# A change to a kernel

A Trainium2 kernel in raw Bass. Each change is traced through the code before it is run; then its result is given, and at the end why.

## The inputs

From the reference program:

~~~python
D_MODEL = 1024
BATCH = 1
SEQ = 2048
DEPTH = 2
GRID_W = 64
CTX_LEN = 256
D_MIX = 1024
FOUR_GROUPS = 4
FOUR_DIM = 64
D_FOUR = FOUR_GROUPS * FOUR_DIM
NA_HEADS = 6
NA_HEAD_DIM = 64
D_NA = NA_HEADS * NA_HEAD_DIM
NA_KH = 8
NA_KW = 16
GLA_HEADS = 4
GLA_DK = 48
GLA_DV = 96
D_GLA_K = GLA_HEADS * GLA_DK
D_GLA_V = GLA_HEADS * GLA_DV
GLA_RANK = 16
GLA_TAU = 16.0
GLA_CHUNK = 64
ROPE_BASE = 10000.0
EPS = 1e-6
IN_SIZES = (D_FOUR, D_FOUR, D_NA, D_NA, D_NA, D_NA, D_GLA_K, D_GLA_K, D_GLA_V, D_GLA_V, GLA_RANK, GLA_RANK)
D_IN = sum(IN_SIZES)
IN_SPLITS = tuple(int(s) for s in np.cumsum(IN_SIZES)[:-1])
_first_inputs = first_inputs
_narrow_inputs = first_inputs
DEPTH_2 = 1
N_HEADS = 8
HEAD_DIM = 64
ATTN_WIDTH = N_HEADS * HEAD_DIM
DILATIONS = ((128, 1), (512, 4), (2048, 16))
BLK = 128
ROPE_THETA = 10000.0
GMLP_GROUPS = 4
GMLP_WIDTH = D_MODEL // 2
GMLP_GROUP_DIM = GMLP_WIDTH // GMLP_GROUPS
CHUNK = 128
IN_COLS = 4 * ATTN_WIDTH + 3 * GMLP_WIDTH
def setup_inputs(seed=0):
    out = dict(first_inputs(seed))
    for name, value in second_inputs(seed + 1).items():
        if name != "x":
            out[name + "_2"] = value
    return out
def setup_inputs(seed=0):
    import zlib
    import numpy as np
    out = dict(_drawn_inputs(seed))
    spreads = {}
    factors = {'ctx': 3.016,
     'q_norm_2': 8.0,
     'k_norm_2': 8.0,
     'ln_v_g_2': 5.587,
     'ln_v_b_2': 6.109,
     'b_spatial_2': 2.918,
     'g_ple_2': 2.861,
     'b_ple_gate_2': 2.991}
    for name, (base, spread) in spreads.items():
        noise = np.random.default_rng([zlib.crc32(name.encode()), seed]).standard_normal(out[name].shape)
        drawn = base * np.exp(spread * noise) if base else spread * noise
        out[name] = __import__('jax').numpy.asarray(drawn.astype(out[name].dtype))
    for name, factor in factors.items():
        out[name] = (out[name] * factor).astype(out[name].dtype)
    return out
~~~

## The kernel

This version passes the check below. Parts that the changes do not touch are left out, as marked.

~~~python
import math
import numpy as np
import concourse.bass as bass
from concourse import mybir
from contextlib import contextmanager
F32 = mybir.dt.float32
F32R = mybir.dt.float32r
I32 = mybir.dt.int32
ALU = mybir.AluOpType
ACT = mybir.ActivationFunctionType
AX = mybir.AxisListType
D = 1024
KC = D // 128
LX, LC = 2048, 256
LT = LX + LC
NT = LT // 128
NX = LX // 128
DEPTH = 2
EPS = 1e-6
D_FOUR, D_NA, D_GK, D_GV = 256, 384, 192, 384
NA_H, NA_D = 6, 64
GRID = 64
ROWS = LX // GRID
KH, KW = 8, 16
GH, GDK, GDV, RANK, CH = 4, 48, 96, 16, 64
NCH = LT // CH
CM = 12
TM = 1024 + D_NA + D_GV
HB, HD = 8, 64
WB = 3584
N1, N2 = 128, 16
ORW = 512 + 2 * HB
NEGBIG = -1e30
LOWEST = -3e38
HIGHEST = 3e38
class Phase:
    def __init__(self, nc, name):
        self.nc, self.name = nc, name
    def sb(self, name, shape, dt=F32):
        return self.nc.alloc_sbuf_tensor(f"{self.name}_{name}", list(shape), dt)
    def ps(self, name, shape=(128, 512)):
        return self.nc.alloc_psum_tensor(f"{self.name}_{name}", list(shape), F32)
    def sem(self, name):
        return self.nc.alloc_semaphore(f"{self.name}_{name}")
# ... lines 45 to 115 left out
                    nc.vector.tensor_tensor(keep["scale"][:, :, s], tp[:, 16 + s:32:2], nw[:, :], ALU.mult)
def norm_transpose(P, nc, src, hT, ident, eps, groups, scale_of, shift_of, pre=None):
# ... lines 118 to 135 left out
    rows = lambda g, n: src(g).rearrange("(t p) d -> p t d", p=128)[:, 4 * (g % 4):4 * (g % 4) + n, :]
    with nc.Block() as block:
# ... lines 138 to 148 left out
        def _(pool):
            for g in range(G + 1):
                if pre and g < G:
                    n = groups[g]
                    pool.wait_ge(pre_ok, g + 1)
                    pool.dma_start(rows(g, n), xb[g % 3][:, 0:n, :]).then_inc(pre_out, 16)
# ... lines 155 to 162 left out
        def act_evac(act, g):
            n = groups[g]
            for k in range(1, KC, 2):
                act.wait_ge(tp_ok, KC * g + k + 1)
                lo_taken(act, g, k)
                act.activation(tm[k % 4][:, 0:128 * n], tp[k % 4][:, 0:128 * n], ACT.Identity,
                               scale=scale_of(k, g), bias=shift_of(k, g))
                act.drain().then_inc(ev_act, 1)
                act.activation(hT.hi[:, k, 512 * g:512 * g + 128 * n], tm[k % 4][:, 0:128 * n], ACT.Copy).then_inc(hi_ok[1], 1)
        @block.scalar
        def _(act):
            for g, n in enumerate(groups):
                for s in range(stats):
# ... lines 176 to 182 left out
                    act.activation(ss[:, g % 2, 4:4 + n], ss[:, g % 2, 0:n], ACT.Sqrt,
                                   scale=1.0 / D, bias=eps[:, 0:1]).then_inc(ss_ok, 1)
# ... lines 185 to 240 left out
def project_cm(P, nc, hT, w, dst, ends):
    NC = len(ends)
    blocks = [(c, a, min(a + 512, e)) for c, e in enumerate(ends) for a in range(0, e, 512)]
    first = [min(n for n, x in enumerate(blocks) if x[0] == c) for c in range(NC)] + [len(blocks)]
# ... lines 245 to 253 left out
    with nc.Block() as block:
        @block.sync
        def _(sp):
# ... lines 257 to 261 left out
            for c in range(NC):
                if c + 1 < NC:
                    load(c + 1)
                sp.wait_ge(ev_dve, evens(first[c + 1]))
                sp.wait_ge(ev_act, odds(first[c + 1]))
# ... lines 267 to 280 left out
        def _(dve):
            def split(c):
                dve.wait_ge(w_in[c % 2], 16 * (c // 2 + 1))
                if c >= 2:
                    dve.wait_ge(mm_ok, first[c - 1])
# ... lines 286 to 298 left out
        def _(act):
            for n, (c, a, b) in enumerate(blocks):
                if n % 2:
# ... lines 302 to 304 left out
                    act.activation(zo[c % 2][:, a:b], acc[n % 6][:, 0:b - a], ACT.Copy).then_inc(ev_act, 1)
def project_tm(P, nc, hT, w, dst, widths, funcs, tiles, heads=None):
# ... lines 307 to 406 left out
class Neighbourhood:
    def __init__(self, P, last):
        self.last = last
# ... lines 410 to 435 left out
    def scale(self, nc, pool):
# ... lines 437 to 440 left out
    def bias(self, nc, dve):
# ... lines 442 to 453 left out
def fourier_phase(nc, l, io, keep, na):
    with phase(nc, f"four{l}") as P:
# ... lines 456 to 466 left out
        fx_in, w_in, d1_in, d2_in, w2_mm, w2_ok, ab_mm, ab_dve, ab_act, y_mm, y_ev, o_mm, o_ev = [P.sem(s) for s in (
# ... lines 468 to 476 left out
        with nc.Block() as block:
# ... lines 478 to 496 left out
            def _(pool):
                na.clear(nc, pool)
                na.scale(nc, pool)
                for n in range(NO):
                    pool.wait_ge(o_ev, n + 1)
# ... lines 502 to 510 left out
            def _(pe):
# ... lines 512 to 539 left out
                for n in range(NO):
                    if n >= 2:
                        pe.wait_ge(o_ev, n - 1)
# ... lines 543 to 555 left out
            def _(dve):
# ... lines 557 to 563 left out
                for n in range(NO):
# ... lines 565 to 567 left out
                    nc.vector.tensor_copy(fo[n % 3][:, :], acc[n % 2][:, 0:256]).then_inc(o_ev, 1)
            @block.scalar
            def _(act):
                for t in range(1, NAB, 2):
                    act.wait_ge(ab_mm, t + 1)
                    act.activation(ab[:, t, :], acc[3][:, :], ACT.Copy).then_inc(ab_act, 1)
                for t in range(N2):
# ... lines 575 to 577 left out
                    act.activation(yo[t % 4][:, :], acc[4 + t % 2][:, :], ACT.Copy).then_inc(y_ev, 1)
def neighbourhood_phase(nc, l, io, keep, na):
    with phase(nc, f"na{l}") as P:
        q, kk, t2, ti = na.q, na.kk, na.t2, na.ti
        v = P.sb("v", [128, NT, D_NA])
        s_sb = [P.sb(f"s{j}", [128, 832]) for j in range(3)]
        pt = [P.sb(f"pt{j}", [128, 7, 128]) for j in range(2)]
# ... lines 585 to 590 left out
        (v_in, s_mm, m_ok, e_ok, ta_mm, tb_mm, ta_ev, tb_ev, pv_mm, o_ev) = [P.sem(s) for s in (
# ... lines 592 to 601 left out
        NU = len(units)
# ... lines 603 to 610 left out
        with nc.Block() as block:
            @block.sync
            def _(sp):
                sp.dma_start(v[:, :, :], io["ztm"][:, 1024:1024 + D_NA].rearrange("(t p) c -> p t c", p=128)).then_inc(v_in, 16)
                for i, t in enumerate(tiles):
                    sp.wait_ge(o_ev, i + 1)
# ... lines 617 to 620 left out
            def _(pe):
                def score_pair(p):
                    i, c = units[2 * p][0], units[2 * p][1] // 2
                    tok, w0, nr, _, _ = tiles[i]
                    if p >= 1:
                        pe.wait_ge(m_ok, 2 * p)
# ... lines 627 to 632 left out
                    last.then_inc(s_mm, 1)
                def transposes(n):
                    i, h = units[n]
                    pe.wait_ge(e_ok, n + 1)
                    ks = key_tiles(i)
                    if n >= 1:
                        pe.wait_ge(ta_ev, n)
                    local = [x for x in ks if x[0] == 0]
                    for _, j, nk, c0, _ in local:
                        last = nc.tensor.transpose(tpa[0:nk, j * 128:(j + 1) * 128], s_sb[n % 3][:, c0:c0 + nk], keep["ident"][:, :])
                    (last if local else pe.drain()).then_inc(ta_mm, 1)
                    if n >= 1:
                        pe.wait_ge(tb_ev, n)
                    for bk, j, nk, c0, _ in ks:
                        if bk == 1:
                            last = nc.tensor.transpose(tpb[0:nk, j * 128:(j + 1) * 128], s_sb[n % 3][:, c0:c0 + nk], keep["ident"][:, :])
                    last.then_inc(tb_mm, 1)
                def values(n):
                    i, h = units[n]
                    pe.wait_ge(ta_ev, n + 1)
                    pe.wait_ge(tb_ev, n + 1)
                    if h == 0 and i >= 2:
                        pe.wait_ge(o_ev, i - 1)
                    ks = key_tiles(i)
                    for m, (bk, j, nk, _, vt) in enumerate(ks):
                        last = nc.tensor.matmul(ops[i % 2][:, h * 64:(h + 1) * 64], pt[n % 2][0:nk, 4 * bk + j, :],
                                                v[0:nk, vt, h * 64:(h + 1) * 64], start=(m == 0), stop=(m == len(ks) - 1))
                    last.then_inc(pv_mm, 1)
# ... lines 661 to 672 left out
            def _(dve):
                def softmax_max(n):
# ... lines 675 to 677 left out
                    dve.wait_ge(s_mm, n // 2 + 1)
                    if n >= 3:
                        dve.wait_ge(tb_mm, n - 2)
                    ps, ss, m = sp_ps[h % 2], s_sb[n % 3], st[:, i % 2, h, :]
                    if inner:
                        nc.vector.tensor_tensor_reduce(out=ss[:, 0:wl + 256], in0=ps[:, 0:wl + 256], in1=ti[:, h, :], scale=-1.0,
                                                       scalar=HIGHEST, op0=ALU.add, op1=ALU.min, accum_out=m[:, 1:2]).then_inc(m_ok, 1)
                        return
                    if nr:
                        bias = t2[:, h, b0:b0 + nr, :].rearrange("p r c -> p (r c)")
# ... lines 688 to 690 left out
                    nc.vector.tensor_scalar(ss[:, wl:wl + 256], ps[:, wl:wl + 256], -1.0, m[:, 0:1] if nr else HIGHEST,
                                            ALU.mult, ALU.min, accum_out=m[:, 1:2]).then_inc(m_ok, 1)
                def probs_out(n):
                    i, h = units[n]
                    dve.wait_ge(ta_mm, n + 1)
                    if n >= 2:
                        dve.wait_ge(pv_mm, n - 1)
                    if tiles[i][2]:
                        nc.vector.tensor_copy(pt[n % 2][:, 0:4, :], tpa[:, :].rearrange("p (a b) -> p a b", b=128)).then_inc(ta_ev, 1)
                    else:
                        dve.drain().then_inc(ta_ev, 1)
                def out(i):
                    dve.wait_ge(pv_mm, NA_H * (i + 1))
                    dve.wait_ge(e_ok, NA_H * (i + 1))
# ... lines 705 to 708 left out
                    nc.vector.tensor_tensor(o[i % 2][:, :].rearrange("p (h d) -> p h d", d=64),
                                            ops[i % 2][:, 0:D_NA].rearrange("p (h d) -> p h d", d=64),
                                            rd[:, i % 2, :, None].to_broadcast([128, NA_H, 64]), ALU.mult).then_inc(o_ev, 1)
# ... lines 712 to 721 left out
            def _(act):
                def exps(n):
                    i, h = units[n]
                    w = tiles[i][2] * GRID + 256
                    act.wait_ge(m_ok, n + 1)
                    if h == 0 and i >= 2:
                        act.wait_ge(o_ev, i - 1)
                    m = st[:, i % 2, h, :]
                    act.activation(s_sb[n % 3][:, 0:w], s_sb[n % 3][:, 0:w], ACT.Exp, scale=-1.0, bias=m[:, 1:2],
                                   accum_out=m[:, 3:4]).then_inc(e_ok, 1)
                exps(0)
                for n in range(NU):
# ... lines 734 to 736 left out
                    if n >= 2:
                        act.wait_ge(pv_mm, n - 1)
# ... lines 739 to 743 left out
def gla_phase(nc, l, io, keep):
# ... lines 745 to 751 left out
    with phase(nc, f"gla{l}") as P:
# ... lines 753 to 768 left out
        S = P.sb("S", [128, 2, NCH, GDV])
# ... lines 770 to 779 left out
        NB = len(batches)
# ... lines 781 to 793 left out
        with nc.Block() as block:
            @block.sync
            def _(sp):
# ... lines 797 to 803 left out
                for dst, src in ((mask[:, :, :], io["gla_mask"]), (start[:, :], io["chunk_start"]),
# ... lines 805 to 807 left out
                    sp.dma_start(dst, src).then_inc(m["cst_in"], 16)
                for hh in range(2):
# ... lines 810 to 816 left out
                    c0 = 1024 + D_NA + hh * 2 * GDV
                    sp.dma_start(v[:, :, :], io["ztm"][:, c0:c0 + 2 * GDV].rearrange("(t p) c -> p t c", p=128)).then_inc(m["v_in"], 16)
# ... lines 819 to 823 left out
            def _(pe):
# ... lines 825 to 835 left out
                for hh in range(2):
# ... lines 837 to 873 left out
                    for i, steps in enumerate(batches):
                        if i >= 2:
                            pe.wait_ge(m["s_ok"], hh * NB + i - 1)
# ... lines 877 to 885 left out
                    pe.wait_ge(m["s_ok"], (hh + 1) * NB)
# ... lines 887 to 889 left out
                    for n in range(NO):
# ... lines 891 to 896 left out
                        for h in range(2):
# ... lines 898 to 900 left out
                            for cc in range(2):
                                for d in range(2):
                                    c = 2 * n + cc
                                    last = nc.tensor.matmul(ops[g % 2][h][64 * cc:64 * cc + 64, 0:GDV],
                                                            qd[d][64 * h:64 * h + 64, c * 64:(c + 1) * 64],
                                                            S[64 * h:64 * h + 64, d, c, :], start=False, stop=(d == 1),
                                                            skip_group_check=True)
                        last.then_inc(m["o_mm"], 1)
            @block.vector
            def _(dve):
# ... lines 911 to 913 left out
                for hh in range(2):
# ... lines 915 to 957 left out
                    for i, steps in enumerate(batches):
                        dve.wait_ge(m["u_mm"], hh * NB + i + 1)
# ... lines 960 to 967 left out
                    for n in range(NO):
# ... lines 969 to 976 left out
                        nc.vector.tensor_tensor(asum[g % 2][:, :, :], at[:, :, 0, :], at[:, :, 1, :], ALU.add).then_inc(m["a_ok"], 1)
                        dve.drain()
            @block.scalar
            def _(act):
                for hh in range(2):
                    for d in range(2):
# ... lines 983 to 991 left out
                        act.activation(t1[d][:, :], t1[d][:, :], ACT.Ln, bias=1.0).then_inc(m["ln_ok"], 1)
                    if hh:
                        act.wait_ge(m["o_mm"], NO)
                    for d in range(2):
# ... lines 996 to 999 left out
                        act.activation(qd[d][:, 0:LQ], b[d][:, 0:LQ], ACT.Exp, scale=1.0 / 16).then_inc(m["exp_q"], 1)
                        act.wait_ge(m["end_ok"], r + 1)
                        act.activation(t1[d][:, :], t1[d][:, :], ACT.Exp, scale=1.0 / 16).then_inc(m["exp_e"], 1)
                        act.activation(kd[d][:, 0:LQ], b[d][:, 0:LQ], ACT.Exp, scale=-1.0 / 16).then_inc(m["exp_k"], 1)
                    for d in range(2):
                        r = 2 * hh + d
                        for g in range(KG):
                            act.wait_ge(m["kt_mm"], KG * r + g + 1)
                            n = len(group(g))
                            act.activation(kt[d][:, 4 * g:4 * g + n, :],
                                           turn(d, g)[:, 0:128 * n].rearrange("p (a b) -> p a b", b=128), ACT.Copy).then_inc(m["kt_act"], 1)
# ... lines 1011 to 1018 left out
def out_phase(nc, l, io, keep):
# ... lines 1020 to 1022 left out
    with phase(nc, f"out{l}") as P:
# ... lines 1024 to 1036 left out
        w_in, ss_ok, sr_ok, m_ok, t_mm, t_dve, t_act, y_mm, y_ok, x_ok = [P.sem(s) for s in (
# ... lines 1038 to 1040 left out
        ld = [P.sem(f"ld{j}") for j in range(2)]
        xl = [P.sem(f"xl{j}") for j in range(3)]
        xo = [P.sem(f"xo{j}") for j in range(3)]
        with nc.Block() as block:
            @block.sync
            def _(sp):
# ... lines 1047 to 1050 left out
                for t in range(NO):
                    rows = slice(t * 128, (t + 1) * 128)
                    if t >= 2:
                        sp.wait_ge(m_ok, t - 1)
                        sp.wait_ge(t_mm, t - 1)
                    sp.dma_start(mx[t % 2][:, :], io["mix"][rows, :]).then_inc(ld[t % 2], 16)
                    sp.dma_start(gt[t % 2][:, :], io["ztm"][rows, 0:D]).then_inc(ld[t % 2], 16)
# ... lines 1058 to 1074 left out
            def _(dve):
                def mixed(t):
                    j = t % 2
                    g = mx[j][:, 640:1024].rearrange("p (h d) -> p h d", d=GDV)
                    dve.wait_ge(ld[j], 32 * (t // 2 + 1))
                    nc.vector.tensor_tensor(sq[:, :, :], g, g, ALU.mult)
                    dve.drain()
                    nc.vector.tensor_reduce(ss[:, j, 0, :], sq[:, :, :], AX.X, ALU.add).then_inc(ss_ok, 1)
# ... lines 1083 to 1090 left out
                    nc.vector.tensor_tensor(g, g, sq[:, :, :], ALU.mult).then_inc(m_ok, 1)
                def taken(t):
                    j = t % 2
                    dve.wait_ge(t_mm, t + 1)
                    if t >= 2:
                        dve.wait_ge(y_mm, t - 1)
                    for i in range(2):
                        if i:
                            dve.wait_ge(t_act, t + 1)
                        src = tp[j][i][:, :].rearrange("p (a b) -> p a b", b=128)
                        hi = mT[j].hi[:, 4 * i:4 * i + 4, :]
                        if i == 0:
                            nc.vector.tensor_copy(hi, src)
                            dve.drain()
                        last = nc.vector.tensor_tensor(mT[j].lo[:, 4 * i:4 * i + 4, :], src, hi.bitcast(F32), ALU.subtract)
                    last.then_inc(t_dve, 1)
                def residual(t):
                    j = t % 2
                    dve.wait_ge(y_mm, t + 1)
                    s = 0 if t < NX else 1
# ... lines 1111 to 1114 left out
                    nc.vector.tensor_tensor(x[t % 3][:, :], x[t % 3][:, :], y[:, :], ALU.add).then_inc(x_ok, 1)
# ... lines 1116 to 1121 left out
                for t in range(NO):
                    taken(t)
# ... lines 1124 to 1129 left out
            def _(act):
                def root(t):
                    act.wait_ge(ss_ok, t + 1)
                    act.activation(ss[:, t % 2, 1, :], ss[:, t % 2, 0, :], ACT.Sqrt, scale=1.0 / GDV, bias=keep["eps"][:, 0:1]).then_inc(sr_ok, 1)
                root(0)
                for k in range(KC):
                    act.wait_ge(raw_in[k], 16)
                    act.activation(w.hi[:, k, :], raw[k][:, :], ACT.Copy).then_inc(w_hi, 1)
                for t in range(NO):
                    act.wait_ge(t_mm, t + 1)
                    if t >= 2:
                        act.wait_ge(y_mm, t - 1)
                    act.activation(mT[t % 2].hi[:, 4:8, :], tp[t % 2][1][:, :].rearrange("p (a b) -> p a b", b=128), ACT.Copy).then_inc(t_act, 1)
# ... lines 1143 to 1145 left out
            def _(pe):
                def transposes(t):
                    pe.wait_ge(m_ok, t + 1)
                    if t >= 2:
                        pe.wait_ge(t_dve, t - 1)
                    for k in range(KC):
                        last = nc.tensor.transpose(tp[t % 2][k // 4][:, (k % 4) * 128:(k % 4 + 1) * 128],
                                                   mx[t % 2][:, k * 128:(k + 1) * 128], keep["ident"][:, :])
                    last.then_inc(t_mm, 1)
# ... lines 1155 to 1167 left out
class HeadNormRope:
    def __init__(self, P, nc, io, keep):
        self.nc, self.io, self.keep = nc, io, keep
        self.pos_i = P.sb("pos", [128, NX], I32)
        self.pos_f = P.sb("posf", [128, NX])
        self.inv = P.sb("inv", [128, 32])
        self.ang = P.sb("ang", [128, NX, 32])
        self.trn = P.sb("trn", [128, NX, 32])
        self.sc = P.sb("sc", [128, 2, NX, 32])
# ... lines 1177 to 1185 left out
    def load(self, sp):
        io = self.io
        for dst, src in ((self.pos_i[:, :], io["positions"]), (self.inv[:, :], bcast_rows(io["inv_freq"], 32)),
                         (self.wqk[:, 0, :], bcast_rows(io["q_norm"], HD)), (self.wqk[:, 1, :], bcast_rows(io["k_norm"], HD))):
            sp.dma_start(dst, src).then_inc(self.cst_in, 16)
# ... lines 1191 to 1194 left out
    def tables_dve(self, dve):
# ... lines 1196 to 1207 left out
        nc.vector.tensor_tensor(ang[:, :, :], self.pos_f[:, :, None].to_broadcast([128, NX, 32]),
                                self.inv[:, None, :].to_broadcast([128, NX, 32]), ALU.mult)
        dve.drain()
        for w, (turn, add) in enumerate(((0.25, math.pi / 2), (0.0, 0.0))):
            if w:
                dve.wait_ge(self.sc_ok, 1)
            nc.vector.tensor_scalar(trn[:, :, :], ang[:, :, :], 1 / TWO_PI, turn, ALU.mult, ALU.add)
            dve.drain()
            nc.vector.tensor_scalar(trn[:, :, :], trn[:, :, :], MAGIC, None, ALU.add)
# ... lines 1217 to 1220 left out
            nc.vector.scalar_tensor_tensor(whole, trn[:, :, :], -C1, ang[:, :, :], ALU.mult, ALU.add)
            dve.drain()
            nc.vector.scalar_tensor_tensor(whole, trn[:, :, :], -C2, whole, ALU.mult, ALU.add)
            dve.drain()
            nc.vector.scalar_tensor_tensor(whole, trn[:, :, :], -C3, whole, ALU.mult, ALU.add)
            dve.drain()
            nc.vector.tensor_scalar(whole, whole, add, LIM, ALU.add, ALU.min)
# ... lines 1228 to 1231 left out
    def act(self, act, u, bank):
# ... lines 1233 to 1237 left out
        act.activation(self.ss[:, j, 1, :], self.ss[:, j, 0, :], ACT.Sqrt, scale=1.0 / HD,
                       bias=self.keep["eps"][:, 0:1]).then_inc(self.sr_ok, 1)
    def dve(self, dve, u, bank, out, bank_read, stored, stores):
        nc, j = self.nc, u % 2
        x, t, w = self.x[j], u % NX, u // NX
# ... lines 1243 to 1248 left out
        nc.vector.tensor_reduce(self.ss[:, j, 0, :], self.sq[j][:, :, :], AX.X, ALU.add).then_inc(self.ss_ok, 1)
# ... lines 1250 to 1262 left out
    def pool(self, pool, u, out, stored, stores):
        nc, x, t = self.nc, self.x[u % 2], u % NX
# ... lines 1265 to 1272 left out
        nc.gpsimd.tensor_tensor(y[:, :, 32:64], self.pp[:, 0, :, :], self.pp[:, 1, :, :], ALU.add).then_inc(self.y_pool, 1)
# ... lines 1274 to 1279 left out
        self.wo = Split(P.sb, "wo", [128, KC, D])
        self.raw_in = [P.sem(f"raw_in{j}") for j in range(2)]
        self.hi_ok, self.lo_ok, self.plain_in = P.sem("hi_ok"), P.sem("lo_ok"), P.sem("plain_in")
    def load(self, sp, io, raw, k):
        if k >= 2:
            sp.wait_ge(self.lo_ok, k - 1)
        sp.dma_start(raw[k % 2][:, :], io["w_out2"][k * 128:(k + 1) * 128, :]).then_inc(self.raw_in[k % 2], 16)
    def plain(self, P):
        self.wg = P.sb("wg", [128, KC, D])
        self.wp = P.sb("wp", [128, 2, D])
    def load_plain(self, sp, io):
        sp.dma_start(self.wg[:, :, :], io["w_ple_gate"].rearrange("(k p) n -> p k n", p=128)).then_inc(self.plain_in, 16)
        sp.dma_start(self.wp[:, :, :], io["w_ple_proj"].rearrange("(k p) n -> p k n", p=128)).then_inc(self.plain_in, 16)
    def split(self, nc, pool, raw, k):
        pool.wait_ge(self.raw_in[k % 2], 16 * (k // 2 + 1))
        nc.gpsimd.tensor_copy(self.wo.hi[:, k, :], raw[k % 2][:, :]).then_inc(self.hi_ok, 1)
        pool.wait_ge(self.hi_ok, k + 1)
        nc.gpsimd.tensor_tensor(self.wo.lo[:, k, :], raw[k % 2][:, :], self.wo.hi[:, k, :].bitcast(F32), ALU.subtract).then_inc(self.lo_ok, 1)
def branch_phase(nc, io, keep, fw):
    blocks = []
    for br, r in enumerate((1, 4, 16)):
        for c in range(r):
# ... lines 1302 to 1324 stand in the diff
        x = [P.sb(f"x{j}", [128, D]) for j in range(3)]
# ... lines 1326 to 1339 stand in the diff
        def rows(name, n):
            br, r, c, b = blocks[n]
            base = io["z2"] if name == "z2" else io["branch"][br]
            return base.rearrange("(n r) c -> r n c", r=r)[c, b * 128:(b + 1) * 128, :]
        def halves(n):
            return (0, 1) if blocks[n][3] else (1,)
        def tokens(n, b0, nb):
            _, r, c, b = blocks[n]
            return slice(c + r * 128 * (b + b0), c + r * (128 * (b + b0 + nb) - 1) + 1, r)
        with nc.Block() as block:
            @block.sync
            def _(sp):
# ... lines 1352 to 1369 stand in the diff
                        fw.load(sp, io, raw, n // 4)
                    sp.wait_ge(o_ev, n + 1)
                    sp.dma_start(rows("branch", n), o[n % 2][:, :]).then_inc(out[n % 2], 16)
                for j in range(2):
# ... lines 1374 to 1496 stand in the diff
        wo, wg, wp = fw.wo, fw.wg, fw.wp
        ws = P.sb("ws", [128, 4, 128])
        wsT = P.sb("wsT", [128, 4, 128])
        tril = P.sb("tril", [128, 128])
        bs = P.sb("bs", [128, 4])
        lg, lb = P.sb("lg", [128, 512]), P.sb("lb", [128, 512])
        bg = P.sb("bg", [128, D])
        gp = P.sb("gp", [128, KC])
        ob = [P.sb(f"ob{j}", [128, 3, ORW]) for j in range(2)]
        z = [P.sb(f"z{j}", [128, 4, 512]) for j in range(2)]
        h = [P.sb(f"h{j}", [128, D]) for j in range(4)]
        pl = [P.sb(f"pl{j}", [128, 256]) for j in range(2)]
        plT = [P.sb(f"plT{j}", [128, 2, 128]) for j in range(4)]
        mx = [P.sb(f"mx{j}", [128, D]) for j in range(2)]
        mT = Split(P.sb, "mT", [128, KC, 128])
        hn = P.sb("hn", [128, D])
        hT = P.sb("hT", [128, KC, 128])
        mTf = P.sb("mTf", [128, 4, 128])
        sg = P.sb("sg", [128, D])
        sg2 = P.sb("sg2", [128, D])
        bn = P.sb("bn", [128, 6])
# ... lines 1518 to 1520 left out
        accO = [P.ps(f"accO{i}") for i in range(2)]
        accG = [P.ps(f"accG{i}") for i in range(2)]
        accP = [P.ps(f"accP{i}") for i in range(2)]
        TD, TE = P.ps("TD"), P.ps("TE")
# ... lines 1525 to 1532 left out
        for t in range(-2, NX + 1):
            for kind, u in (("mix", t + 1), ("hn", t), ("pre", t + 2)):
                if 0 <= u < NX:
                    idx[(kind, u)] = len(order)
                    order.append((kind, u))
        ok = lambda t: 0 <= t < NX
        with nc.Block() as block:
            @block.sync
            def _(sp):
                for dst, src in ((ws[:, :, :], io["w_spatial"].rearrange("g t s -> t g s")), (tril[:, :], io["tril"]),
# ... lines 1543 to 1545 left out
                    sp.dma_start(dst, src).then_inc(m["cst_in"], 16)
                def load(t):
                    rows = slice(t * 128, (t + 1) * 128)
# ... lines 1549 to 1551 left out
                    sp.dma_start(ob[t % 2][:, :, :], io["branch"][:, rows, :].rearrange("b p c -> p b c")).then_inc(ldz[t % 2], 16)
                    sp.dma_start(z[t % 2][:, :, :].rearrange("p a b -> p (a b)"), io["z2"][rows, 1536:WB]).then_inc(ldz[t % 2], 16)
                    sp.dma_start(pl[t % 2][:, :], io["p2"][rows, :]).then_inc(ldz[t % 2], 16)
                    if t >= 4:
                        sp.wait_ge(out[t % 4], 16 * (t // 4))
                    sp.dma_start(h[t % 4][:, :], io["xres"][rows, :]).then_inc(ldh[t % 4], 16)
                for t in range(NX):
# ... lines 1559 to 1562 left out
            def _(pool):
                for t in range(-2, NX + 1):
# ... lines 1565 to 1572 left out
                for j in range(4):
                    pool.wait_ge(out[j], 16 * (NX // 4))
            @block.tensor
            def _(pe):
# ... lines 1577 to 1581 left out
                def spread(src, key):
                    banks_free(key)
                    for k in range(KC):
                        last = nc.tensor.transpose((TD if k < 4 else TE)[:, (k % 4) * 128:(k % 4 + 1) * 128],
                                                   src[:, k * 128:(k + 1) * 128], keep["ident"][:, :])
                        if k == 3:
                            last.then_inc(m["d_mm"], 1)
                    last.then_inc(m["e_mm"], 1)
                pe.wait_ge(m["cst_in"], 16 * NCST)
                for g in range(4):
                    last = nc.tensor.transpose(TD[:, g * 128:(g + 1) * 128], ws[:, g, :], keep["ident"][:, :])
                last.then_inc(m["wsT_mm"], 1)
                for t in range(-2, NX + 1):
# ... lines 1595 to 1603 left out
                    if ok(t + 1):
                        pe.wait_ge(m["mx_ok"], t + 2)
                        spread(mx[(t + 1) % 2], ("mix", t + 1))
# ... lines 1607 to 1624 left out
                    if ok(t):
                        pe.wait_ge(m["hn_ok"], t + 1)
                        spread(hn, ("hn", t))
                    if ok(t + 2):
# ... lines 1629 to 1635 left out
                        for k in range(2):
                            last = nc.tensor.transpose(TE[:, k * 128:(k + 1) * 128], pl[u % 2][:, k * 128:(k + 1) * 128], keep["ident"][:, :])
                        last.then_inc(m["e_mm"], 1)
            @block.vector
            def _(dve):
                vec = nc.vector
                def layernorm(u):
# ... lines 1643 to 1655 left out
                    vec.tensor_tensor(v, v, lb[:, :], ALU.add).then_inc(m["vln_ok"], 1)
                def combine(u):
# ... lines 1658 to 1667 left out
                    vec.tensor_tensor(sm[:, 4, 0, :], sm[:, 3, 0, :], sm[:, 3, 1, :], ALU.add)
                    dve.drain()
                    vec.tensor_tensor(sm[:, 4, 0, :], sm[:, 4, 0, :], sm[:, 3, 2, :], ALU.add)
# ... lines 1671 to 1679 left out
                    vec.tensor_tensor(b[:, 0, 0:512], b[:, 0, 0:512], b[:, 1, 0:512], ALU.add)
                    dve.drain()
                    vec.tensor_tensor(b[:, 0, 0:512], b[:, 0, 0:512], b[:, 2, 0:512], ALU.add)
# ... lines 1683 to 1687 left out
                    for g in range(4):
                        c = slice(g * 128, (g + 1) * 128)
                        last = vec.scalar_tensor_tensor(mo[:, 512 + g * 128:640 + g * 128], TD[:, c], bs[:, g:g + 1], z[u % 2][:, 2, c], ALU.add, ALU.mult)
# ... lines 1691 to 1697 left out
                for t in range(-2, NX + 1):
# ... lines 1699 to 1714 left out
                    if ok(t + 1):
# ... lines 1716 to 1718 left out
                        src = TD[:, :].rearrange("p (a b) -> p a b", b=128)
                        vec.tensor_copy(mT.hi[:, 0:4, :], src)
                        dve.drain()
                        vec.tensor_tensor(mT.lo[:, 0:4, :], src, mT.hi[:, 0:4, :].bitcast(F32), ALU.subtract).then_inc(m["d_ev"], 1)
                    if ok(t - 1):
# ... lines 1724 to 1737 left out
                        vec.tensor_tensor(h[u % 4][:, :], h[u % 4][:, :], sg[:, :], ALU.add).then_inc(m["out_ok"], 1)
# ... lines 1739 to 1746 left out
            def _(act):
                for t in range(-2, NX + 1):
                    if ok(t):
# ... lines 1750 to 1752 left out
                        act.activation(ss[:, t % 2, 1:2], ss[:, t % 2, 0:1], ACT.Sqrt, scale=1.0 / D, bias=keep["eps"][:, 0:1]).then_inc(m["h_ss"], 1)
                    if ok(t + 2):
                        u = t + 2
                        act.wait_ge(m["sd_ok"], u + 1)
                        act.activation(mv[:, u % 2, 2:3], mv[:, u % 2, 1:2], ACT.Sqrt, bias=keep["eps"][:, 0:1]).then_inc(m["sr_ok"], 1)
                    if ok(t + 1):
# ... lines 1759 to 1763 left out
                        act.activation(mTf[:, :, :], TE[:, :].rearrange("p (a b) -> p a b", b=128), ACT.Copy).then_inc(m["e_ev"], 1)
# ... lines 1765 to 1772 left out
                    if ok(t + 2):
                        u = t + 2
                        act.wait_ge(m["ed_ok"], u + 1)
                        act.activation(sm[:, 2, :, :], sm[:, 1, :, :], ACT.Exp).then_inc(m["ex_ok"], 1)
# ... lines 1777 to 1779 left out
                        act.activation(plT[u % 4][:, :, :], TE[:, 0:256].rearrange("p (a b) -> p a b", b=128), ACT.Copy).then_inc(m["e_ev"], 1)
# ... lines 1781 to 1805 left out
    last = l == DEPTH - 1
# ... lines 1807 to 1827 left out
def program(nc, io):
    keep = {
        "ident": nc.alloc_sbuf_tensor("ident", [128, 128], F32),
        "eps": nc.alloc_sbuf_tensor("eps", [128, 1], F32),
        "shift": nc.alloc_sbuf_tensor("shift", [128, KC, 2], F32),
        "scale": nc.alloc_sbuf_tensor("scale", [128, KC, 2], F32),
    }
    with phase(nc, "start") as P:
        ident_in, eps_ok = P.sem("ident_in"), P.sem("eps_ok")
        with nc.Block() as block:
            @block.sync
            def _(sp):
                sp.dma_start(keep["ident"][:, :], io["ident"]).then_inc(ident_in, 16)
# ... lines 1841 to 1891 left out
def shape_tables():
# ... lines 1893 to 1912 left out
    rows, cols = (pos // GRID).astype(f4), (pos % GRID).astype(f4)
# ... lines 1914 to 1955 left out
~~~

## The check

Each version is built for the chip and then run in the instruction-level simulator with its race detector on. The run must end, and the outputs must be finite and agree with the reference within bounds. A version can fail by a data race, a semaphore race, a deadlock, NaN or inf, wrong values, a read of memory that it has not written, or a refusal by the build. The simulator fills memory that was never written with NaN and refuses most reads of bytes that still belong to an earlier tile. The race detector takes semaphore waits and drains, with what follows from them, as order. Queue order serves between TensorE's matmuls and transposes, except in the row-tile case below; on another engine it does not order a compute instruction's write after an earlier compute instruction's read, whatever the distance. It also counts as data races, when nothing orders them, two engines on one PSUM bank and 32-partition quadrant, reads included; two matmuls from different row tiles of one tiling mode into one bank and quadrant; and two Pool instructions in which different Q7 cores both read or both write the same 16 partitions, the cores being counted from each operand's start partition. A wait on an engine's compute instruction covers its earlier compute instructions. Most reads of SBUF or PSUM bytes last written under another tensor's name are refused, padding included.

## Change 1, to the kernel above

~~~diff
--- before.py
+++ after.py
@@ -1302,23 +1302,9 @@
             for b in range(LX // r // 128):
                 blocks.append((br, r, c, b))
     NB = len(blocks)
-    NG = 4 * NB
-    steps = []
-    use = {}
-    def add(kind, i):
-        use[(kind, i)] = len(steps)
-        steps.append((kind, i))
-    add("q", 0)
-    add("k", 0)
-    for g in range(NG):
-        add("p", g)
-        if g % 4 == 0 and g // 4 + 1 < NX:
-            add("q", g // 4 + 1)
-            add("k", g // 4 + 1)
-    first = {}
-    for u, (kind, i) in enumerate(steps):
-        g = i if kind == "p" else 4 * (i - 1)
-        first.setdefault(g, []).append(u)
+    NS = 2 * NB
+    NU = 2 * NX
+    AHEAD = 3
     with phase(nc, "br") as P:
         band = P.sb("band", [128, 256])
         raw = [P.sb(f"raw{j}", [128, D]) for j in range(2)]
@@ -1326,14 +1312,17 @@
         vp = [P.sb(f"v{j}", [128, 512]) for j in range(5)]
         qT = P.sb("qT", [128, 4, LX])
         kT = P.sb("kT", [128, 4, LX])
-        s_sb = [P.sb(f"s{j}", [128, 2, 256]) for j in range(2)]
-        pt = [P.sb(f"pt{j}", [128, 4, 128]) for j in range(2)]
+        s_sb = [P.sb(f"s{j}", [128, 2, 2, 256]) for j in range(2)]
+        pt = [P.sb(f"pt{j}", [128, 2, 4, 128]) for j in range(2)]
+        ot = [P.sb(f"ot{j}", [128, 2, 128]) for j in range(2)]
         o = [P.sb(f"o{j}", [128, ORW]) for j in range(2)]
         S = [[P.ps(f"S{h}{j}") for j in range(2)] for h in range(2)]
-        T = [P.ps(f"T{j}") for j in range(2)]
-        O = [P.ps(f"O{j}") for j in range(2)]
-        band_in, s_mm, m_ok, e_ok, t_mm, pv_mm, o_ev, t_ev = [P.sem(s) for s in (
-            "band_in", "s_mm", "m_ok", "e_ok", "t_mm", "pv_mm", "o_ev", "t_ev")]
+        T = [P.ps(f"T{a}") for a in range(2)]
+        O, OT = P.ps("O"), P.ps("OT")
+        (band_in, s_mm, m_ok, e_ok, x_mm, x_ev, pv_mm, ot_ev, back_mm, o_ev) = [P.sem(n) for n in (
+            "band_in", "s_mm", "m_ok", "e_ok", "x_mm", "x_ev", "pv_mm", "ot_ev", "back_mm", "o_ev")]
+        t_mm = [P.sem(f"t_mm{a}") for a in range(2)]
+        t_ev = [P.sem(f"t_ev{a}") for a in range(2)]
         ld = [P.sem(f"ld{j}") for j in range(3)]
         lv = [P.sem(f"lv{j}") for j in range(5)]
         out = [P.sem(f"out{j}") for j in range(2)]
@@ -1352,18 +1341,19 @@
                 sp.dma_start(band[:, :], io["band"]).then_inc(band_in, 16)
                 def load_x(t):
                     if t >= 3:
-                        sp.wait_ge(t_mm, use[("k", t - 3)] + 1)
+                        sp.wait_ge(x_mm, 2 * t - 4)
                     sp.dma_start(x[t % 3][:, :], io["z2"][t * 128:(t + 1) * 128, 0:D]).then_inc(ld[t % 3], 16)
                 def load_v(n):
                     if n >= 5:
-                        sp.wait_ge(pv_mm, 4 * (n - 3))
+                        sp.wait_ge(pv_mm, 2 * (n - 3))
                     sp.dma_start(vp[n % 5][:, :], rows("z2", n)[:, D:D + 512]).then_inc(lv[n % 5], 16)
+                for n in range(3):
+                    load_x(n)
                 for n in range(2):
-                    load_x(n)
                     load_v(n)
                 for n in range(NB):
-                    if n + 2 < NX:
-                        load_x(n + 2)
+                    if n + 3 < NX:
+                        load_x(n + 3)
                     if n + 2 < NB:
                         load_v(n + 2)
                     if n % 4 == 2 and n // 4 < KC:
@@ -1374,123 +1364,157 @@
                     sp.wait_ge(out[j], 16 * (NB // 2))
             @block.tensor
             def _(pe):
-                def transposes(u):
-                    kind, i = steps[u]
-                    if u >= 2:
-                        pe.wait_ge(t_ev, u - 1)
-                    if kind == "p":
-                        pe.wait_ge(e_ok, i + 1)
-                        hs = halves(i // 4)
+                def scores(s):
+                    n = s // 2
+                    if s % 2 == 0:
+                        pe.wait_ge(x_ev, 2 * min(n, NX - 1) + 2)
+                    if s >= 2:
+                        pe.wait_ge(m_ok, s - 1)
+                    hs = halves(n)
+                    for a in range(2):
+                        p = 2 * (s % 2) + a
                         for h in range(2):
-                            for w in hs:
-                                last = nc.tensor.transpose(T[u % 2][:, (2 * h + w) * 128:(2 * h + w + 1) * 128],
-                                                           s_sb[i % 2][:, h, w * 128:(w + 1) * 128], keep["ident"][:, :])
-                    else:
-                        pe.wait_ge(ld[i % 3], 16 * (i // 3 + 1))
-                        o0 = 0 if kind == "q" else 512
-                        for c in range(4):
-                            last = nc.tensor.transpose(T[u % 2][:, c * 128:(c + 1) * 128],
-                                                       x[i % 3][:, o0 + c * 128:o0 + (c + 1) * 128], keep["ident"][:, :])
-                    last.then_inc(t_mm, 1)
-                def scores(g):
-                    n, p = g // 4, g % 4
-                    if p == 0:
-                        pe.wait_ge(t_ev, use[("k", min(n, NX - 1))] + 1)
-                    if g >= 2:
-                        pe.wait_ge(m_ok, g - 1)
+                            last = nc.tensor.matmul(S[h][s % 2][:, 256 * a + 128 * hs[0]:256 * a + 256],
+                                                    qT[64 * h:64 * h + 64, p, tokens(n, 0, 1)],
+                                                    kT[64 * h:64 * h + 64, p, tokens(n, hs[0] - 1, len(hs))], start=True, stop=True)
+                    last.then_inc(s_mm, 1)
+                def spread(u):
+                    t, o0 = u // 2, 512 * (u % 2)
+                    if u % 2 == 0:
+                        pe.wait_ge(ld[t % 3], 16 * (t // 3 + 1))
+                    if u >= 1:
+                        pe.wait_ge(x_ev, u)
+                    for c in range(4):
+                        last = nc.tensor.transpose(T[1][:, c * 128:(c + 1) * 128],
+                                                   x[t % 3][:, o0 + c * 128:o0 + (c + 1) * 128], keep["ident"][:, :])
+                    last.then_inc(x_mm, 1)
+                def transposes(s, a):
+                    pe.wait_ge(e_ok, 2 * s + a + 1)
+                    if s >= 1:
+                        pe.wait_ge(t_ev[a], s)
+                    if a == 1:
+                        pe.wait_ge(x_ev, min(s + AHEAD + 1, NU))
+                    for h in range(2):
+                        for w in halves(s // 2):
+                            last = nc.tensor.transpose(T[a][:, (2 * h + w) * 128:(2 * h + w + 1) * 128],
+                                                       s_sb[s % 2][:, a, h, w * 128:(w + 1) * 128], keep["ident"][:, :])
+                    last.then_inc(t_mm[a], 1)
+                def values(s):
+                    n = s // 2
+                    for a in range(2):
+                        pe.wait_ge(t_ev[a], s + 1)
+                    if s % 2 == 0:
+                        pe.wait_ge(lv[n % 5], 16 * (n // 5 + 1))
+                    if s >= 1:
+                        pe.wait_ge(ot_ev, s)
                     hs = halves(n)
-                    for h in range(2):
-                        last = nc.tensor.matmul(S[h][g % 2][:, hs[0] * 128:256], qT[64 * h:64 * h + 64, p, tokens(n, 0, 1)],
-                                                kT[64 * h:64 * h + 64, p, tokens(n, hs[0] - 1, len(hs))], start=True, stop=True)
-                    last.then_inc(s_mm, 1)
-                def values(g):
-                    n, p = g // 4, g % 4
-                    pe.wait_ge(t_ev, use[("p", g)] + 1)
-                    if p == 0:
-                        pe.wait_ge(lv[n % 5], 16 * (n // 5 + 1))
-                    if p == 0 and n >= 2:
-                        pe.wait_ge(o_ev, n - 1)
-                    hs = halves(n)
-                    for h in range(2):
-                        c = slice((2 * p + h) * 64, (2 * p + h + 1) * 64)
+                    for a in range(2):
+                        c = 128 * (2 * (s % 2) + a)
                         for w in hs:
-                            last = nc.tensor.matmul(O[n % 2][:, c], pt[g % 2][:, 2 * h + w, :], vp[(n - 1 + w) % 5][:, c],
-                                                    start=(w == hs[0]), stop=(w == 1))
+                            for h in range(2):
+                                last = nc.tensor.matmul(OT[64 * h:64 * h + 64, 128 * a:128 * a + 128],
+                                                        vp[(n - 1 + w) % 5][:, c + 64 * h:c + 64 * h + 64], pt[s % 2][:, a, 2 * h + w, :],
+                                                        start=(w == hs[0]), stop=(w == 1), skip_group_check=True)
                     last.then_inc(pv_mm, 1)
-                transposes(0)
-                transposes(1)
+                def back(s):
+                    pe.wait_ge(ot_ev, s + 1)
+                    if s % 2 == 0 and s >= 2:
+                        pe.wait_ge(o_ev, s // 2)
+                    for a in range(2):
+                        c = 128 * (2 * (s % 2) + a)
+                        last = nc.tensor.transpose(O[:, c:c + 128], ot[s % 2][:, a, :], keep["ident"][:, :])
+                    last.then_inc(back_mm, 1)
+                for u in range(AHEAD):
+                    spread(u)
                 scores(0)
-                for g in range(NG + 1):
-                    if g + 1 < NG:
-                        scores(g + 1)
-                    if g < NG:
-                        for u in first[g]:
-                            transposes(u)
-                    if g >= 1:
-                        values(g - 1)
+                for s in range(NS + 2):
+                    if s + 1 < NS:
+                        scores(s + 1)
+                    if s + AHEAD < NU:
+                        if s >= 1:
+                            pe.wait_ge(t_ev[1], s)
+                        spread(s + AHEAD)
+                    if s < NS:
+                        transposes(s, 0)
+                    if 1 <= s <= NS:
+                        values(s - 1)
+                    if s >= 2:
+                        back(s - 2)
+                    if s < NS:
+                        transposes(s, 1)
             @block.gpsimd
             def _(pool):
                 for k in range(KC):
                     fw.split(nc, pool, raw, k)
             @block.vector
             def _(dve):
-                def maxima(g):
-                    n, p = g // 4, g % 4
-                    dve.wait_ge(s_mm, g + 1)
-                    if g >= 2:
-                        dve.wait_ge(t_mm, use[("p", g - 2)] + 1)
-                    if p == 0 and n >= 2:
+                def maxima(s):
+                    n = s // 2
+                    dve.wait_ge(s_mm, s + 1)
+                    if s % 2 == 0 and n >= 2:
                         dve.wait_ge(out[n % 2], 16 * (n // 2))
-                    a = 128 * halves(n)[0]
-                    for h in range(2):
-                        last = nc.vector.tensor_tensor_reduce(out=s_sb[g % 2][:, h, a:256], in0=S[h][g % 2][:, a:256], in1=band[:, a:256],
-                                                              scale=-1.0, scalar=HIGHEST, op0=ALU.add, op1=ALU.min,
-                                                              accum_out=o[n % 2][:, 512 + 2 * p + h:513 + 2 * p + h])
+                    c0 = 128 * halves(n)[0]
+                    for a in range(2):
+                        if s >= 2:
+                            dve.wait_ge(t_mm[a], s - 1)
+                        for h in range(2):
+                            c = 512 + 4 * (s % 2) + 2 * a + h
+                            last = nc.vector.tensor_tensor_reduce(out=s_sb[s % 2][:, a, h, c0:256], in0=S[h][s % 2][:, 256 * a + c0:256 * a + 256],
+                                                                  in1=band[:, c0:256], scale=-1.0, scalar=HIGHEST, op0=ALU.add, op1=ALU.min,
+                                                                  accum_out=o[n % 2][:, c:c + 1])
                     last.then_inc(m_ok, 1)
-                def take(u):
-                    kind, i = steps[u]
-                    dve.wait_ge(t_mm, u + 1)
-                    src = T[u % 2][:, :].rearrange("p (a b) -> p a b", b=128)
-                    if kind != "p":
-                        nc.vector.tensor_copy((qT if kind == "q" else kT)[:, :, i * 128:(i + 1) * 128], src).then_inc(t_ev, 1)
-                        return
-                    if i >= 2:
-                        dve.wait_ge(pv_mm, i - 1)
-                    if len(halves(i // 4)) == 2:
-                        nc.vector.tensor_copy(pt[i % 2][:, :, :], src).then_inc(t_ev, 1)
+                def take(s, a):
+                    dve.wait_ge(t_mm[a], s + 1)
+                    if s >= 2:
+                        dve.wait_ge(pv_mm, s - 1)
+                    src = T[a][:, :].rearrange("p (a b) -> p a b", b=128)
+                    if len(halves(s // 2)) == 2:
+                        nc.vector.tensor_copy(pt[s % 2][:, a, :, :], src).then_inc(t_ev[a], 1)
                     else:
-                        nc.vector.tensor_copy(pt[i % 2][:, 1::2, :], src[:, 1::2, :]).then_inc(t_ev, 1)
-                take(0)
-                take(1)
+                        nc.vector.tensor_copy(pt[s % 2][:, a, 1::2, :], src[:, 1::2, :]).then_inc(t_ev[a], 1)
                 dve.wait_ge(band_in, 16)
                 maxima(0)
-                for g in range(NG):
-                    if g + 1 < NG:
-                        maxima(g + 1)
-                    for u in first[g]:
-                        if u >= 2:
-                            take(u)
+                for s in range(NS):
+                    if s + 1 < NS:
+                        maxima(s + 1)
+                    for a in range(2):
+                        take(s, a)
             @block.scalar
             def _(act):
-                def exps(g):
-                    n, p = g // 4, g % 4
-                    act.wait_ge(m_ok, g + 1)
-                    if p == 0 and n >= 2:
-                        act.wait_ge(out[n % 2], 16 * (n // 2))
-                    a = 128 * halves(n)[0]
-                    for h in range(2):
-                        last = act.activation(s_sb[g % 2][:, h, a:256], s_sb[g % 2][:, h, a:256], ACT.Exp, scale=-1.0,
-                                              bias=o[n % 2][:, 512 + 2 * p + h:513 + 2 * p + h],
-                                              accum_out=o[n % 2][:, 520 + 2 * p + h:521 + 2 * p + h])
-                    last.then_inc(e_ok, 1)
+                def taken(u):
+                    t = u // 2
+                    act.wait_ge(x_mm, u + 1)
+                    act.activation((kT if u % 2 else qT)[:, :, t * 128:(t + 1) * 128],
+                                   T[1][:, :].rearrange("p (a b) -> p a b", b=128), ACT.Copy).then_inc(x_ev, 1)
+                def exps(s):
+                    n = s // 2
+                    act.wait_ge(m_ok, s + 1)
+                    c0 = 128 * halves(n)[0]
+                    for a in range(2):
+                        for h in range(2):
+                            c = 512 + 4 * (s % 2) + 2 * a + h
+                            last = act.activation(s_sb[s % 2][:, a, h, c0:256], s_sb[s % 2][:, a, h, c0:256], ACT.Exp, scale=-1.0,
+                                                  bias=o[n % 2][:, c:c + 1], accum_out=o[n % 2][:, c + 8:c + 9])
+                        last.then_inc(e_ok, 1)
+                def values_out(s):
+                    act.wait_ge(pv_mm, s + 1)
+                    if s >= 2:
+                        act.wait_ge(back_mm, s - 1)
+                    act.activation(ot[s % 2][:, :, :], OT[:, 0:256].rearrange("p (a b) -> p a b", b=128), ACT.Copy).then_inc(ot_ev, 1)
+                for u in range(AHEAD):
+                    taken(u)
                 exps(0)
-                for g in range(NG + 1):
-                    if g + 1 < NG:
-                        exps(g + 1)
-                    if g and g % 4 == 0:
-                        n = g // 4 - 1
-                        act.wait_ge(pv_mm, 4 * (n + 1))
-                        act.activation(o[n % 2][:, 0:512], O[n % 2][:, :], ACT.Copy).then_inc(o_ev, 1)
+                for s in range(NS + 2):
+                    if s + AHEAD < NU:
+                        taken(s + AHEAD)
+                    if s + 1 < NS:
+                        exps(s + 1)
+                    if 1 <= s <= NS:
+                        values_out(s - 1)
+                    if s >= 3 and s % 2:
+                        n = (s - 3) // 2
+                        act.wait_ge(back_mm, s - 1)
+                        act.activation(o[n % 2][:, 0:512], O[:, :], ACT.Copy).then_inc(o_ev, 1)
 def last_phase(nc, io, keep, fw):
     with phase(nc, "fin") as P:
         fw.plain(P)
~~~

### Trace

**Step 1, the hunks in order.**
- Setup: the `steps`/`use`/`first` tables go; `NS = 2 * NB`, `NU = 2 * NX`, `AHEAD = 3` come in. There are 16 + 16 + 16 blocks, so NB = 48, NS = 96, NU = 32.
- Buffers: `s_sb` and `pt` double and `ot` is new. PSUM becomes `S` 4 banks, `T` 2, `O` 1, `OT` 1. New semaphores are `x_mm`, `x_ev`, `ot_ev`, `back_mm`, `t_mm[a]` and `t_ev[a]`.
- Sync: three `x` tiles are loaded first, then `load_x(n + 3)`; the waits are now in `x_mm` and `pv_mm`.
- Tensor: `scores`, `spread`, `transposes(s, a)`, `values` into `OT`, and `back` into `O`.
- Vector: `maxima(s)` covers two head pairs; `take(s, a)`.
- Scalar: `taken`, `exps`, `values_out`, and the copy of `O` to `o` at odd s from 3. The `out` wait in `exps` is removed.

**Step 2, space.** PSUM has 8 banks and eight are used. In SBUF, `s_sb` grows by 4 KiB, `pt` by 4 KiB and `ot` adds 2 KiB. The phase holds qT and kT at 64 KiB, `wo` hi and lo at 64, x 12, v 10, raw 8, s 8, pt 8, ot 2, o 4.1 and band 1. That is about 181 KiB before small items, well under the 208 KiB usable. Space is no concern on the printed lines.

**Step 3, sync loads.** `load_x(3)` waits `x_mm >= 2`, meaning spreads 0 and 1 of tile 0 are done, so slot 0 is free. `load_x(15)` waits 26, meaning u = 25, the second half of tile 12. `load_v(5)` waits `pv_mm >= 4`, steps 0 to 3, which are blocks 0 and 1; slot 0 was read last by block 1. Both hold.

**Step 4, spreads and scores.** Does `scores(s+1)` have its q and k? Before iteration s, spreads 0..s+2 are issued. `scores(2)` at s=1 waits `x_ev >= 4`; spread 3 was issued at s=0, so it can be met. `scores(30)` waits 32 at s=29; spread 31 was issued at s=28. ACT matches with `taken(s+3)` ahead of `exps(s+1)`. PE does not run short here.

**Step 5, bank T[1], shared by two kinds.** `spread(s+3)` waits `t_ev[1] >= s` and `x_ev >= s+3`; `transposes(s,1)` waits `t_ev[1] >= s` and `x_ev >= min(s+4, 32)`. So ACT's read, DVE's read and the PE writes alternate. At s=29 the value is 32, the last `x_ev`. T[0] has only `t_mm[0]`/`t_ev[0]`. Ordered.

**Step 6, S banks and row tiles.** `scores` with h=0 uses rows 0-63 and writes `S[0][...]`; h=1 uses rows 64-127 and writes `S[1][...]`. Different row tiles never share a bank. Reuse waits `m_ok >= s-1`, which is `maxima(s-2)`. Fine.

**Step 7, OT accumulation and layout.** Output partitions 64h are separate quadrants. By the Trainium skill's PSUM page, a start clears bits over a whole bank in the quadrants written, not data. The a=0 groups finish both w before a=1 starts, so the clear harms nothing. `OT` holds dims × queries; `back` transposes `ot[:, a, :]` into columns 128p, where head 2p+h sits at 128p+64h, the old layout. Columns `512 + 4*(s%2) + 2a + h` equal the old `512 + 2p + h`. Values are right as far as they are computed.

**Step 8, s_sb, pt, ot.** `maxima(s)` waits `t_mm[a] >= s-1`, and those transposes waited `e_ok`, so exps(s-2) is covered for that a. `take` waits `pv_mm >= s-1`. `values_out` waits `back_mm >= s-1`; `values(s)` waits `ot_ev >= s`. With one half, only odd slots of T are written and only `1::2` is read.

**Step 9, the o buffer.** Is the removed `act.wait_ge(out[n % 2], ...)` still covered? `maxima` at even s waits for `out`, and `exps` waits `m_ok`, so it is by transitivity. But can that `out` be reached in time?

ACT runs in this order:
- before the loop: `taken(0..2)`, `exps(0)`
- s=0: `taken(3)`, `exps(1)`
- s=1: `taken(4)`, `exps(2)`, `values_out(0)`
- s=2: `taken(5)`, `exps(3)`, `values_out(1)`
- s=3: `taken(6)`, `exps(4)`, `values_out(2)`, then the copy for n = (3-3)//2 = 0, which increments `o_ev` to 1.

`exps(4)` begins with `act.wait_ge(m_ok, 5)`. The fifth `m_ok` comes from `maxima(4)`. There n = 2 and s is even, so DVE runs `dve.wait_ge(out[0], 16 * (2 // 2))`, a wait for 16.

`out[0]` is incremented only by the store `sp.dma_start(rows("branch", n), o[n % 2]...)`, first for n = 0. Before it stands `sp.wait_ge(o_ev, n + 1)`, a wait for 1. `o_ev` is incremented only by the ACT copy, which stands behind `exps(4)` on the same queue.

**Step 10, is the ring closed?** ACT `exps(4)` → DVE `maxima(4)` → SP store of block 0 → ACT copy of block 0 → behind `exps(4)`. Could another increment satisfy a member? `m_ok` has one incrementer per `maxima`, so it stands at 4 after `maxima(3)`. `out[1]` is a different semaphore. The old code copied block 0 at g=4 and met `exps(8)` only at g=7, so block 2 came after the copy. The new copy comes two steps after the block's last score step, which puts it behind block 2's first exps while `o` still has two buffers. No timing escapes it; waits on an engine's queue stand in program order.

**Step 11, does PE or anything else fail sooner?** PE at s=2 runs `back(0)` and at s=3 `values(2)` and `back(1)`; `values(2)` needs `ot_ev >= 2` from `values_out(1)`, available. PE then stops in `transposes(4, 0)` or at `ot_ev`, as a consequence. `scores(4)` needs `x_ev >= 6`, met by `taken(5)`. SP is past `load_x(3)` and `load_v(2)` and waits on `o_ev`. The steps before the stop carry closed waits from steps 3 to 8, so no earlier race shows.

**Step 12, weighing.** The one fault found is a cycle of waits, certain on every schedule, at ACT's s=3 trip with `m_ok` at 4, `out[0]` at 0 and `o_ev` at 0. The other new accesses close. The forecast is a deadlock in the branch phase.

Verdict before the run: it deadlocks (chance of passing: 3 in 100).

### Result

The version deadlocked.

~~~text
DeadlockException: Deadlock detected!
simulate(): machine quiescent with 25 timeline(s) still parked — deadlock:
  core 0 I-30629: parked on SemWait { wait: SyncWait { sync_type: semaphore, id: 114, ant_name: Some("br_o_ev"), wait_mode: sem_ge_imm, wait_value: Some(1), wait_reg: None }, receive_overhead_ns: 0 }
  core 0 I-31001: parked on SemWait { wait: SyncWait { sync_type: semaphore, id: 118, ant_name: Some("br_t_ev1"), wait_mode: sem_ge_imm, wait_value: Some(4), wait_reg: None }, receive_overhead_ns: 12 }
  core 0 I-33934: parked on SemWait { wait: SyncWait { sync_type: semaphore, id: 100, ant_name: Some("fw_raw_in0"), wait_mode: sem_ge_imm, wait_value: Some(16), wait_reg: None }, receive_overhead_ns: 35 }
[cut]
~~~

## Trying a fix

Steps 9 and 10 found it: the store parked on `br_o_ev` at 1 awaits the copy behind `exps(4)`. `br_t_ev1` at 4 is `spread(7)`, behind `take(3, 1)`; `fw_raw_in0` at 16 awaits a load behind that store. The copy must precede `exps(s + 1)`.

~~~diff
--- before.py
+++ after.py
@@ -1508,12 +1508,12 @@
                     if s + AHEAD < NU:
                         taken(s + AHEAD)
+                    if s >= 3 and s % 2:
+                        n = (s - 3) // 2
+                        act.wait_ge(back_mm, s - 1)
+                        act.activation(o[n % 2][:, 0:512], O[:, :], ACT.Copy).then_inc(o_ev, 1)
                     if s + 1 < NS:
                         exps(s + 1)
                     if 1 <= s <= NS:
                         values_out(s - 1)
-                    if s >= 3 and s % 2:
-                        n = (s - 3) // 2
-                        act.wait_ge(back_mm, s - 1)
-                        act.activation(o[n % 2][:, 0:512], O[:, :], ACT.Copy).then_inc(o_ev, 1)
 def last_phase(nc, io, keep, fw):
     with phase(nc, "fin") as P:
~~~

At s=3 the copy needs `back(1)`, which needs `ot_ev` at 2 from the previous trip. `values(2)` before it needs takes of step 2, which precede `maxima(4)`. So the copy, the store, `maxima(4)` and `exps(4)` follow in turn, and the same offsets hold at every odd s. No buffer or count changes. The remaining risk is a race that the early stop hid; the printed waits show none. Chance of passing: 87 in 100.

The patched version passed the check.

The pass confirms that copying block n before `exps(2n + 4)` breaks the ring, and the early stop hid no second fault that this check finds; the patched version was not run on a chip. The patch cures the fault and adds no order that two `o` buffers do not need. A block's first exps stays behind the copy and store of the block two earlier.

## Why change 1 failed

The rule comes from the code: waits on one queue stand in program order, so a copy that a buffer's release waits for must stand on its queue ahead of anything that waits, through other engines, for that buffer's reuse. Before the change the copy at g=4 stood ahead of `exps(8)`, issued at g=7. The Trainium skill's page on debugging hangs lists unsatisfiable semaphore waits as a cause of hangs, so a chip would hang too (not run).

The trace in hindsight. The forecast was right. Steps 9 and 10 decided it, and the run bears them out. Step 11 is false in "PE then stops in `transposes(4, 0)` or at `ot_ev`": at s=4 `scores(5)` passes with `m_ok` at 4, then `pe.wait_ge(t_ev[1], s)` before `spread(7)` needs 4 and finds 3, before either named place. The counts in steps 3, 4, 5 and 9 hold on recount. No second fault was named, and none showed. The patched version keeps two `o` buffers and the copy's trip, s = 2n + 3, and only moves the copy ahead of that trip's exps.

To carry over. When a change moves a buffer's drain, or a copy that the drain waits for, later in a software pipeline, or the buffer's reuse earlier, compare the place where that drain or copy is issued, down to its order within the trip, with the place on the same queue that first waits, directly or through other engines, for that buffer's reuse. The drain or copy must come first; otherwise the pipeline needs another buffer.
